# A change to a kernel

A Trainium2 kernel in Tile for eight cores. Each change is traced through the code before it is run; then its result is given, and at the end why.

## The inputs

From the reference program:

~~~python
D_MODEL = 2048
BATCH = 1
SEQ = 512
DEPTH = 2
HEAD_DIM = 128
H_FOX = 6
H_DSA = 6
H_MEM = 4
D_FOX = H_FOX * HEAD_DIM
D_DSA = H_DSA * HEAD_DIM
D_MEMG = H_MEM * HEAD_DIM
D_MIX = D_FOX + D_DSA + D_MEMG
IDX_HEADS = 16
IDX_DIM = 64
INDEX_TOPK = 256
N_MEM = 256
Q_BLOCK = 128
ROPE_THETA = 10000.0
LN_EPS = 1e-5
ALPHA = (2 * DEPTH) ** 0.25
BETA = (8 * DEPTH) ** -0.25
NEG = -1e30
SPLITS = (
    D_FOX, D_FOX, D_FOX, D_FOX, H_FOX,
    D_DSA, D_DSA, D_DSA, D_DSA,
    IDX_HEADS * IDX_DIM, IDX_DIM, IDX_HEADS,
    D_MEMG, D_MEMG,
)
N_IN = sum(SPLITS)
kernel_name = "hybrid_fox_dsa_memory_deepnorm"
_drawn_inputs = setup_float32
def setup_float32(seed: int = 0) -> dict:
    key = jax.random.key(0)
    ks = jax.random.split(key, 8)
    x = jax.random.normal(ks[0], (BATCH, SEQ, D_MODEL), jnp.float32)
    mem = jax.random.normal(ks[1], (BATCH, N_MEM, D_MODEL), jnp.float32)
    w_in = jax.random.normal(ks[2], (DEPTH, D_MODEL, N_IN), jnp.float32) * D_MODEL ** -0.5
    b_forget = 3.0 + 0.5 * jax.random.normal(ks[3], (DEPTH, H_FOX), jnp.float32)
    w_mem_kv = jax.random.normal(ks[4], (DEPTH, D_MODEL, 2 * D_MEMG), jnp.float32) * D_MODEL ** -0.5
    w_out = jax.random.normal(ks[5], (DEPTH, D_MIX, D_MODEL), jnp.float32) * (D_MIX ** -0.5) * BETA
    ln_gain = 1.0 + 0.05 * jax.random.normal(ks[6], (DEPTH, D_MODEL), jnp.float32)
    ln_bias = 0.02 * jax.random.normal(ks[7], (DEPTH, D_MODEL), jnp.float32)
    return {"x": x, "mem": mem, "w_in": w_in, "b_forget": b_forget, "w_mem_kv": w_mem_kv,
            "w_out": w_out, "ln_gain": ln_gain, "ln_bias": ln_bias}
def setup_float32(seed=0):
    import zlib
    import numpy as np
    out = dict(_drawn_inputs(seed))
    spreads = {}
    factors = {'mem': 3.724, 'b_forget': 22.944, 'w_mem_kv': 3.653}
    for name, (base, spread) in spreads.items():
        noise = np.random.default_rng([zlib.crc32(name.encode()), seed]).standard_normal(out[name].shape)
        drawn = base * np.exp(spread * noise) if base else spread * noise
        out[name] = __import__('jax').numpy.asarray(drawn.astype(out[name].dtype))
    for name, factor in factors.items():
        out[name] = (out[name] * factor).astype(out[name].dtype)
    return out
def setup_inputs():
    return {k: jnp.asarray(v).astype(jnp.bfloat16) for k, v in setup_float32(0).items()}
~~~

## The kernel

This version passes the check below.

~~~python
import numpy as np
import ml_dtypes
import concourse.bass as bass
import concourse.tile as tile
from concourse import mybir
BF = mybir.dt.bfloat16
F32 = mybir.dt.float32
ALU = mybir.AluOpType
ACTF = mybir.ActivationFunctionType
AX = mybir.AxisListType
G8 = [list(range(8))]
NEG = -1e30
ALPHA = float((2 * 2) ** 0.25)
EPS = 1e-5
QSCALE = float(128 ** -0.5)
NK = (256, 256, 384, 512)
def input_shard_spec():
    return {}
def _tables():
    def tab(half):
        inv = (np.float32(10000.0) ** (-np.arange(half, dtype=np.float32) / np.float32(half))).astype(np.float32)
        ang = np.arange(512, dtype=np.float32)[:, None] * inv[None, :]
        c, s = np.cos(ang).T, np.sin(ang).T
        return np.concatenate([c, c], 0), np.concatenate([s, s], 0)
    c128, s128 = tab(64)
    c64, s64 = tab(32)
    c64, s64 = np.concatenate([c64, c64], 0), np.concatenate([s64, s64], 0)
    pos = np.arange(512)
    caus = np.where(pos[:, None] >= pos[None, :], 0.0, NEG).astype(np.float32)
    per = np.zeros((8, 128, 3712), np.float32)
    own = np.zeros((8, 128, 130), np.float32)
    for r in range(8):
        dsa = 3 <= r < 6
        per[r, :, 0:512] = c128 if dsa else 1.0
        per[r, :, 512:1024] = s128 if dsa else 0.0
        m = np.zeros((128, 4, 512), np.float32)
        if r < 6:
            m[:] = caus.reshape(4, 128, 512).transpose(1, 0, 2)
        else:
            m[:, :, 256:] = NEG
        if r < 3:
            for t in range(2):
                for part in range(3):
                    per[r, 32 * part + 2 * r + t, 3072 + t * 128:3072 + t * 128 + 128] = -1.0
        if dsa:
            per[r, :, 3328:3456] = np.eye(128, dtype=np.float32)
        per[r, :, 1024:3072] = m.reshape(128, 2048)
        for kh in range(2):
            for hf in range(2):
                p0, q0 = 64 * kh + 32 * hf, 256 * hf + 32 * r
                per[r, p0:p0 + 32, 3456:3712] = caus[q0:q0 + 32, 256 * kh:256 * kh + 256]
        for hf in range(2):
            sl = slice(256 * hf + 32 * r, 256 * hf + 32 * r + 32)
            own[r, :, 32 * hf:32 * hf + 32], own[r, :, 64 + 32 * hf:96 + 32 * hf] = c64[:, sl], s64[:, sl]
        own[r, :, 128], own[r, :, 129] = not dsa, QSCALE * (not dsa)
    bf = ml_dtypes.bfloat16
    return per.reshape(1024, -1).astype(bf), own.reshape(1024, 130)
def _consts():
    rm = np.zeros((128, 128), np.float32)
    r64 = np.zeros((128, 128), np.float32)
    for m in range(64):
        rm[m + 64, m] = -1.0
        rm[m, m + 64] = 1.0
    for b in (0, 64):
        for m in range(32):
            r64[b + m + 32, b + m] = -1.0
            r64[b + m, b + m + 32] = 1.0
    e = np.tile(np.eye(64, dtype=np.float32), (2, 1))
    i1 = np.eye(128, dtype=np.float32)
    hi = np.float32(ml_dtypes.bfloat16(1.0 / QSCALE))
    return np.concatenate([i1, rm, r64, -i1, -hi * i1, -(np.float32(1.0 / QSCALE) - hi) * i1, e], 1).astype(ml_dtypes.bfloat16)
def kernel(tc, ins, outs):
    nc = tc.nc
    x, mem, w_in = ins["x"], ins["mem"], ins["w_in"]
    b_f, w_mem, w_out = ins["b_forget"], ins["w_mem_kv"], ins["w_out"]
    ln_g, ln_b = ins["ln_gain"], ins["ln_bias"]
    out = outs[0]
    per_np, own_np = _tables()
    cst_d = nc.inline_tensor(_consts(), name="cst")
    per_d = nc.inline_tensor(per_np, name="per")
    otab_d = nc.inline_tensor(own_np, name="otab")
    pid = nc.sync.partition_id()
    col_off = nc.sync.snap(256 * pid)
    iq_off = nc.sync.snap(6150 + 128 * pid)
    pid128 = nc.sync.snap(128 * pid)
    ge3 = (pid + 5) // 8
    ge6 = (pid + 2) // 8
    q_off = nc.sync.snap(256 * pid + 2310 * ge3 + 3408 * ge6)
    g_off = nc.sync.snap(2304 + 256 * pid + 2310 * ge3 + 1616 * ge6)
    k_off = nc.sync.snap(768 + 256 * pid + 2310 * ge3)
    m_off = nc.sync.snap(256 * (pid % 2))
    pid32 = nc.sync.snap(32 * pid)
    pe_pid = nc.tensor.partition_id()
    dv_row = nc.vector.snap(32 * nc.vector.partition_id())
    pe_x = nc.tensor.snap(((pe_pid + 2) // 8) * 4096)
    with (
        tc.sbuf_pool(name="cst", bufs=1) as cp,
        tc.sbuf_pool(name="wts", bufs=1) as wp,
        tc.sbuf_pool(name="act", bufs=1) as ap,
        tc.sbuf_pool(name="wk2", bufs=2) as wk,
        tc.sbuf_pool(name="wk3", bufs=3) as wk3,
        tc.psum_pool(name="pmm", bufs=3) as pmm,
        tc.psum_pool(name="pss", bufs=2) as pss,
        tc.psum_pool(name="ppt", bufs=2) as ppt,
        tc.psum_pool(name="pms", bufs=1) as pms,
    ):
        dma = nc.sync.dma_start
        def gather(dsts, srcs, pat="R p f -> S p R f"):
            with tc.collective(replica_groups=G8, shared_outs=list(dsts), sems=len(dsts)) as cc:
                inc = [cc.remote_dma_broadcast_einops(d, s, remote_sem=cc.sems[i], repeat=pat) for i, (d, s) in enumerate(zip(dsts, srcs))]
                for i, d in enumerate(dsts):
                    cc.wait_inc(cc.sems[i], inc[i], acquire=[d])
        def alltoall(dst, src):
            with tc.collective(replica_groups=G8, shared_outs=[dst[:]], sems=1) as cc:
                (rs,) = cc.sems
                inc = cc.remote_dma_broadcast_einops(dst[:], src[:], remote_sem=rs, rearrange="R p S f -> S p R f")
                cc.wait_inc(rs, inc, acquire=[dst[:]])
        def gated(ins_, on):
            if on is not None:
                tc.add_manual_dep(ins_.ins, on.ins.name, mybir.DependencyInfo(mybir.DependencyClass.Sync, mybir.DependencyReason.DATA), reason="dma order")
        vw = lambda a: a.rearrange("(t p) n -> p t n", p=128)
        def load(W, nm, l, on=None):
            wi = w_in[l]
            if nm == "sm":
                t = W[nm] = wp.tile([128, 16, 102], BF, name=f"wsm{l}")
                nc.gpsimd.memset(t[:, :, 80:96], 0.0)
                gated(dma(out=t[:, :, 0:80], in_=vw(w_in[l, :, 7174:7254])), on)
                gated(dma(out=t[:, :, 96:102], in_=vw(w_in[l, :, 3072:3078])), on)
            elif nm == "iq":
                t = W[nm] = wp.tile([128, 16, 128], BF, name=f"wiq{l}")
                gated(dma(out=t[:], in_=vw(w_in[l, :, bass.ds(iq_off, 128)])), on)
            elif nm == "o":
                t = W[nm] = wp.tile([128, 16, 256], BF, name="wo")
                gated(dma(out=t[:], in_=vw(w_out[l, :, bass.ds(col_off, 256)])), on)
            elif nm in "qg":
                t = W[nm] = wp.tile([128, 16, 256], BF, name=f"w{nm}{l}")
                gated(dma(out=t[:], in_=vw(w_in[l, :, bass.ds(q_off if nm == "q" else g_off, 256)])), on)
        def load_kv(W, l, on=None):
            for nm in "kv":
                W[nm] = wp.tile([128, 16, 256], BF, name=f"w{nm}")
            with tc.If(pid < 6) as cmp:
                for d, nm in enumerate("kv"):
                    gated(dma(out=W[nm][:], in_=vw(w_in[l, :, bass.ds(k_off + 768 * d, 256)])), on)
            with cmp.Else():
                for d, nm in enumerate("kv"):
                    gated(dma(out=W[nm][:], in_=vw(w_mem[l, :, bass.ds(m_off + 512 * d, 256)])), on)
        xr = cp.tile([128, 4, 256], BF, name="xr")
        dma(out=xr[:], in_=x[0, :, bass.ds(col_off, 256)].rearrange("(b p) c -> p b c", p=128))
        cst = cp.tile([128, 832], BF, name="cstt")
        dma(out=cst[:], in_=cst_d[:, :])
        ident, rm, r64, nident = (cst[:, i * 128:i * 128 + 128] for i in range(4))
        isq, e2 = cst[:, 512:768], cst[:, 768:832]
        WS = [{}, {}]
        load(WS[0], "sm", 0)
        bfc = cp.tile([128, 2], BF, name="bfc")
        dma(out=bfc[96:102, :], in_=b_f.rearrange("l h -> h l"))
        otab = cp.tile([128, 130], F32, name="otabt")
        lof = otab[:, 128:130]
        dma(out=otab[:], in_=otab_d[bass.ds(pid128, 128), :])
        mrow = ap.tile([32, 2048], BF, name="mrow", tag="yall0")
        dma(out=mrow[:], in_=mem[0, bass.ds(pid32, 32), :])
        per = cp.tile([128, 3712], BF, name="pert")
        cost, sint = per[:, 0:512], per[:, 512:1024]
        mst = per[:, 1024:3072].rearrange("p (b k) -> p b k", b=4)
        flg = per[:, 3328:3456]
        cau2 = per[:, 3456:3712]
        gbc = cp.tile([128, 2, 2], BF, name="gbc")
        gbf = cp.tile([128, 2, 2], F32, name="gbf")
        gbr = cp.tile([128, 2, 256], BF, name="gbr")
        def ln_consts(on):
            for i, src in enumerate((ln_g, ln_b)):
                gated(dma(out=gbc[:, i, :], in_=src[0, bass.ds(col_off, 256)].rearrange("(j p) -> p j", p=128)), on)
                gated(dma(out=gbr[:, i, :], in_=src[1:2, bass.ds(col_off, 256)].to_broadcast([128, 256])), on)
        XM = [cp.tile([128, 2, 16, 256], BF, name=f"XM{hf}") for hf in range(2)]
        XF = [t[:].rearrange("p s t f -> p (s t f)") for t in XM]
        nc.gpsimd.memset(XM[1][:, 1], 0.0)
        bff = cp.tile([128, 2], F32, name="bff")
        nc.vector.tensor_copy(bff[96:102, :], bfc[96:102, :])
        ones6 = cp.tile([128, 1], F32, name="ones6")
        nc.vector.memset(ones6[:], 1.0)
        mhalf = cp.tile([128, 2], F32, name="mhalf")
        nc.vector.memset(mhalf[:], -0.5)
        qbd = cp.tile([128, 8, 128], BF, name="qbd")
        nc.vector.memset(qbd[:], 0.0)
        csp = cp.tile([128, 512], BF, name="csp")
        nc.vector.memset(csp[:], 0.0)
        smo = cp.tile([128, 64], F32, name="smo")
        nc.vector.memset(smo[:], 0.0)
        ORD = [(j, r) for j in range(2) for r in range(8)]
        fr = slice(64, 70)
        T = {}
        def spread(l, hf, xn):
            ps = ppt.tile([128, 2, 256], BF, name="xTps", tag="pt")
            xo = T["xo", l, hf] = ap.tile([128, 2, 256], BF, name=f"xo{l}{hf}")
            for j in range(2):
                for b in range(2):
                    mm = nc.tensor.transpose(ps[:, j, b * 128:b * 128 + 128], xn[:, b, j * 128:j * 128 + 128], ident)
                if l and j == 0:
                    nc.scalar.activation(out=xo[:, j, :], in_=ps[:, j], func=ACTF.Identity, scale=gbf[:, 0, j:j + 1], bias=gbf[:, 1, j:j + 1])
                elif l:
                    nc.vector.tensor_scalar(out=xo[:, j, :], in0=ps[:, j], scalar1=gbf[:, 0, j:j + 1], scalar2=gbf[:, 1, j:j + 1],
                                            op0=ALU.mult, op1=ALU.add)
                elif j == 0:
                    nc.scalar.copy(xo[:, j, :], ps[:, j])
                else:
                    nc.vector.tensor_copy(xo[:, j, :], ps[:, j])
            return mm
        def send(l, hfs):
            gather([XM[hf][:, 0, j * 8:j * 8 + 8, :] for hf in hfs for j in range(2)], [T["xo", l, hf][:, j, :] for hf in hfs for j in range(2)])
        def mem_T():
            ps = ppt.tile([128, 16, 32], BF, name="mTps", tag="pt")
            for j in range(2):
                for r in range(8):
                    nc.tensor.transpose(ps[:, j * 8 + r, :], mrow[:, (2 * r + j) * 128:(2 * r + j) * 128 + 128], ident[0:32, 0:32])
            mo = ap.tile([128, 16, 32], BF, name="mTo", tag="xo10")
            nc.vector.tensor_copy(mo[:], ps[:])
            gather([XM[0][:, 1, j * 8:j * 8 + 8, :].rearrange("p t (r f) -> p t r f", f=32) for j in range(2)],
                   [mo[:, j * 8:j * 8 + 8, :] for j in range(2)], "R p t f -> S p t R f")
        def small(l):
            W = WS[l]
            xw = ap.tile([128, 16, 64], BF, name="xw")
            pk = pss.tile([128, 512], F32, name="pk", tag="s")
            wsm = W["sm"]
            for hf in range(2):
                for j in range(2):
                    nc.vector.tensor_copy(xw[:, j * 8:j * 8 + 8, hf * 32:hf * 32 + 32], XM[hf][:, 0, j * 8:j * 8 + 8, bass.ds(dv_row, 32)])
            for n, (j, r) in enumerate(ORD):
                xs = xw[:, j * 8 + r, :]
                mm = nc.tensor.matmul(pk[0:102, 0:64], wsm[:, 2 * r + j, :], xs, start=n == 0, stop=n == 15, skip_group_check=True)
                if l == 0 and n == 0:
                    gated(dma(out=per[:], in_=per_d[bass.ds(pid128, 128), :]), mm)
                    load(W, "q", l, mm)
                    load(W, "g", l, mm)
                nc.tensor.matmul(pk[0:64, 64:80], xs, wsm[:, 2 * r + j, 64:80], start=False, stop=n == 15, skip_group_check=True)
            ikb = ap.tile([64, 64], BF, name="ikb")
            nc.scalar.copy(ikb[:], pk[0:64, 0:64])
            nc.tensor.matmul(pk[0:64, 128:192], r64[0:64, 0:64], ikb[:], start=True, stop=True, skip_group_check=True)
            ika = ap.tile([64, 64], F32, name="ika")
            nc.vector.tensor_tensor(ika[:], pk[0:64, 0:64], otab[0:64, 0:64], op=ALU.mult)
            ikc = ap.tile([64, 64], F32, name="ikc")
            nc.vector.tensor_tensor(ikc[:], pk[0:64, 128:192], otab[0:64, 64:128], op=ALU.mult)
            nc.vector.tensor_tensor(smo[0:64, :], ika[:], ikc[:], op=ALU.add)
            f6 = slice(96, 102)
            zf = ap.tile([128, 64], F32, name="zf")
            nc.vector.tensor_scalar(out=zf[f6], in0=pk[f6, 0:64], scalar1=bff[f6, l:l + 1], scalar2=None, op0=ALU.add)
            za = ap.tile([128, 64], F32, name="za")
            nc.scalar.activation(out=za[f6], in_=zf[f6], func=ACTF.Abs)
            nc.scalar.activation(out=za[f6], in_=za[f6], func=ACTF.Exp, scale=-1.0)
            nc.scalar.activation(out=za[f6], in_=za[f6], func=ACTF.Ln, bias=1.0)
            nc.vector.scalar_tensor_tensor(out=smo[fr, :], in0=zf[f6], scalar=0.0, in1=za[f6], op0=ALU.min, op1=ALU.subtract)
            sma = T["sma", l] = ap.tile([128, 8, 64], F32, name="sma")
            gather([sma[:]], [smo[:]])
            wsl = ap.tile([128, 8], F32, name="wsl")
            iwv = pk[0:64, 64:80].rearrange("p (j t) -> p t j", t=2)
            for t in range(2):
                nc.vector.tensor_copy(wsl[t * 64:t * 64 + 64, :], iwv[:, t])
            wd = T["wd", l] = ap.tile([128, 8, 64], BF, name="wd")
            nc.vector.tensor_tensor(wd[:], e2.unsqueeze(1).to_broadcast([128, 8, 64]), wsl[:].unsqueeze(2).to_broadcast([128, 8, 64]), op=ALU.mult)
            pi = pss.tile([128, 512], F32, name="pi", tag="s")
            for hf in range(2):
                for n, (j, r) in enumerate(ORD):
                    mm = nc.tensor.matmul(pi[:, hf * 256:hf * 256 + 256], W["iq"][:, 2 * r + j, :], XM[hf][:, 0, j * 8 + r, :],
                                          start=hf == 0 and n == 0, stop=n == 15, skip_group_check=True)
            iqs = ap.tile([128, 8, 2, 32], BF, name="iqs")
            nc.scalar.copy(iqs[:], pi[:].rearrange("p (h s f) -> p s h f", h=2, s=8))
            iqr = T["iqr", l] = ap.tile([128, 8, 64], BF, name="iqr")
            alltoall(iqr, iqs[:].rearrange("p s h f -> p s (h f)"))
        def index(l):
            iqr, sma, wd = (T[n, l] for n in ("iqr", "sma", "wd"))
            pri = pss.tile([128, 512], F32, name="prq", tag="s")
            nc.tensor.matmul(pri[:], r64, iqr[:].rearrange("p s f -> p (s f)"), start=True, stop=True)
            c_, s_ = (otab[:, o:o + 64].unsqueeze(1).to_broadcast([128, 8, 64]) for o in (0, 64))
            ia = wk.tile([128, 8, 64], F32, name="ia", tag="fa")
            nc.vector.tensor_tensor(ia[:], iqr[:], c_, op=ALU.mult)
            ic = wk.tile([128, 8, 64], F32, name="ic", tag="fc")
            nc.vector.tensor_tensor(ic[:], pri[:].rearrange("p (s f) -> p s f", s=8), s_, op=ALU.mult)
            for t in range(2):
                sl = slice(t * 64, t * 64 + 64)
                nc.vector.tensor_tensor(qbd[sl, :, sl], ia[sl], ic[sl], op=ALU.add)
            ki = ap.tile([128, 2, 8, 32], BF, name="ki")
            kiv = sma[0:64].rearrange("p r (h f) -> p h r f", h=2)
            nc.vector.tensor_copy(ki[0:64], kiv)
            nc.scalar.copy(ki[64:128], kiv)
            kif = ki[:].rearrange("p h r f -> p (h r f)")
            psc = pms.tile([128, 512], F32, name="psc", tag="ms")
            for j in range(8):
                p = pss.tile([128, 512], F32, name="pix", tag="s")
                nc.tensor.matmul(p[:], qbd[:, j, :], kif, start=True, stop=True)
                rl = wk.tile([128, 512], BF, name="rl")
                if j % 2 == 0:
                    nc.scalar.activation(out=rl[:], in_=p[:], func=ACTF.Relu)
                else:
                    nc.vector.tensor_scalar(out=rl[:], in0=p[:], scalar1=0.0, scalar2=None, op0=ALU.max)
                for kh in range(2):
                    nc.tensor.matmul(psc[kh * 64:kh * 64 + 64, 0:256], wd[:, j, :], rl[:, kh * 256:kh * 256 + 256],
                                     start=j == 0, stop=j == 7, skip_group_check=True)
            sco = T["sco", l] = ap.tile([128, 256], F32, name="sco")
            nc.vector.tensor_tensor(sco[:], psc[:, 0:256], cau2, op=ALU.add)
        def topk(l):
            sco = T["sco", l]
            srt = ap.tile([128, 128], F32, name="srt")
            wrk = ap.tile([128, 256], F32, name="wrk")
            for it in range(16):
                nc.vector.max(out=srt[:, it * 8:it * 8 + 8], in_=sco[:] if it == 0 else wrk[:])
                if it < 15:
                    nc.vector.match_replace(out=wrk[:], in_to_replace=srt[:, it * 8:it * 8 + 8],
                                            in_values=sco[:] if it == 0 else wrk[:], imm_value=-3e38)
            oth = ap.tile([64, 128], F32, name="oth")
            nc.vector.tensor_copy(oth[:], srt[64:128, :])
            mx = ap.tile([64, 128], F32, name="mx")
            nc.vector.tensor_tensor(mx[:], srt[0:64, :], oth[:, ::-1], op=ALU.max)
            thr = ap.tile([128, 1], F32, name="thr")
            thm = ap.tile([64, 1], F32, name="thm")
            nc.vector.tensor_reduce(out=thm[:], in_=mx[:], axis=AX.X, op=ALU.min)
            for kh in range(2):
                nc.vector.tensor_scalar(out=thr[kh * 64:kh * 64 + 64, :], in0=thm[:], scalar1=-1e29, scalar2=None, op0=ALU.max)
            mb = ap.tile([128, 256], BF, name="mb")
            nc.vector.tensor_scalar(out=mb[:], in0=sco[:], scalar1=thr[:], scalar2=NEG, op0=ALU.is_lt, op1=ALU.mult)
            mall = T["mall", l] = ap.tile([128, 8, 256], BF, name="mall")
            gather([mall[:]], [mb[:]])
        def decay(l):
            lf = wk.tile([128, 2, 8, 32], F32, name="lf", tag="fc")
            nc.scalar.copy(lf[fr], T["sma", l][fr].rearrange("p r (h f) -> p h r f", h=2))
            cum = wk.tile([128, 512], F32, name="cum", tag="fa")
            nc.vector.tensor_tensor_scan(out=cum[fr], data0=ones6[fr].to_broadcast([6, 512]), data1=lf[fr].rearrange("p h r f -> p (h r f)"),
                                         initial=0.0, op0=ALU.mult, op1=ALU.add)
            nc.scalar.copy(csp[fr, :], cum[fr])
            res = wk.tile([128, 512], F32, name="res", tag="fc")
            nc.vector.tensor_tensor(res[fr], cum[fr], csp[fr, :], op=ALU.subtract)
            mdb = ap.tile([128, 512], BF, name="mdb")
            nc.scalar.copy(mdb[fr], res[fr])
            nc.scalar.copy(csp[0:6, :], mdb[fr])
            nc.vector.tensor_tensor(res[fr], res[fr], mdb[fr], op=ALU.subtract)
            nc.scalar.copy(csp[32:38, :], res[fr])
        def proj(l, hf, what):
            W = WS[l]
            X = XM[hf]
            tb = lambda t: t[:, 256 * hf:256 * hf + 256].unsqueeze(1).to_broadcast([128, 2, 256])
            v2 = lambda t: t.rearrange("p (h f) -> p h f", h=2)
            def mms(nm, own):
                p = pmm.tile([128, 512], F32, name=f"p{nm}", tag="mm")
                for h in range(2):
                    for n, (j, r) in enumerate(ORD):
                        c = (j * 8 + r) * 256
                        rhs = X[:, 0, j * 8 + r, :] if own else XF[hf][:, c:c + 4352][:, bass.ds(pe_x, 256)]
                        mm = nc.tensor.matmul(p[:, h * 256:h * 256 + 256], W[nm][:, 2 * r + j, h * 128:h * 128 + 128], rhs,
                                              start=h == 0 and n == 0, stop=n == 15, skip_group_check=True)
                return p, mm
            if what == 'q':
                qT = T["q", l, hf] = ap.tile([128, 2, 512], BF, name=f"qT{hf}")
                p, mm = mms("q", True)
                if l == 0 and hf == 0:
                    load_kv(W, 0, mm)
                if l == 0:
                    load(WS[1], ("sm", "q")[hf], 1, mm)
                qb = wk.tile([128, 512], BF, name="qb")
                nc.scalar.mul(qb[:], p[:], QSCALE)
                pr_ = pmm.tile([128, 512], F32, name="pqr", tag="mm")
                nc.tensor.matmul(pr_[:], rm, qb[:], start=True, stop=True)
                qa = wk.tile([128, 512], F32, name="qa", tag="fa")
                nc.vector.scalar_tensor_tensor(out=v2(qa[:]), in0=v2(p[:]), scalar=QSCALE, in1=tb(cost), op0=ALU.mult, op1=ALU.mult)
                qc = wk.tile([128, 512], F32, name="qc", tag="fc")
                nc.vector.tensor_tensor(v2(qc[:]), v2(pr_[:]), tb(sint), op=ALU.mult)
                nc.vector.tensor_tensor(qT[:, 0, :], qa[:], qc[:], op=ALU.add)
                for i in range(2):
                    nc.tensor.matmul(p[:], isq[:, i * 128:i * 128 + 128], qb[:], start=False, stop=i == 1, skip_group_check=True)
                nc.scalar.activation(out=qT[:, 1, :], in_=p[:], func=ACTF.Copy, scale=lof[:, 1:2])
            if what == 'g':
                gs = T["g", l, hf] = ap.tile([128, 512], BF, name=f"gs{hf}")
                p, mm = mms("g", True)
                if l == 0:
                    load(WS[1], ("iq", "g")[hf], 1, mm)
                th = wk.tile([128, 512], F32, name="th", tag="fa")
                nc.scalar.activation(out=th[:], in_=p[:], func=ACTF.Tanh, scale=0.5)
                nc.vector.scalar_tensor_tensor(out=gs[:], in0=th[:], scalar=1.0, in1=p[:], op0=ALU.add, op1=ALU.mult)
            if what == 'k':
                kT = T["k", l, hf] = ap.tile([128, 512], BF, name=f"kT{hf}")
                p, mm = mms("k", False)
                if hf == 0:
                    load(W, "o", l, mm)
                    if l == 0:
                        ln_consts(mm)
                kb = wk.tile([128, 512], BF, name="kb", tag="qb")
                nc.scalar.copy(kb[:], p[:])
                pr_ = pmm.tile([128, 512], F32, name="pkr", tag="mm")
                nc.tensor.matmul(pr_[:], rm, kb[:], start=True, stop=True)
                ka = wk.tile([128, 512], F32, name="ka", tag="fa")
                nc.vector.tensor_tensor(v2(ka[:]), v2(p[:]), tb(cost), op=ALU.mult)
                kc = wk.tile([128, 512], F32, name="kc", tag="fc")
                nc.vector.tensor_tensor(v2(kc[:]), v2(pr_[:]), tb(sint), op=ALU.mult)
                nc.vector.tensor_tensor(kT[:], ka[:], kc[:], op=ALU.add)
                if hf == 0:
                    kL = T["kl", l] = ap.tile([128, 512], BF, name="kL")
                    nc.tensor.matmul(p[:], nident, kb[:], start=False, stop=True, skip_group_check=True)
                    nc.scalar.activation(out=kL[:], in_=p[:], func=ACTF.Copy, scale=lof[:, 0:1])
            if what == 'v':
                V = T["v", l, hf] = ap.tile([128, 2, 256], BF, name=f"V{hf}")
                p, mm = mms("v", False)
                if l == 0 and hf == 1:
                    load_kv(WS[1], 1)
                vb = wk.tile([128, 512], BF, name="vb", tag="qb")
                nc.scalar.copy(vb[:], p[:])
                pvt = ppt.tile([128, 2, 256], BF, name="pvt", tag="pt")
                for h in range(2):
                    for st in range(2):
                        nc.tensor.transpose(pvt[:, st, h * 128:h * 128 + 128], vb[:, h * 256 + st * 128:h * 256 + st * 128 + 128], ident)
                nc.scalar.copy(V[:], pvt[:])
        def attend(l, hf):
            qT, gs, mall, kL = T["q", l, hf], T["g", l, hf], T["mall", l], T["kl", l]
            yT = ap.tile([128, 512], BF, name=f"yT{hf}")
            yp = pms.tile([128, 512], F32, name="yp", tag="ms")
            for bb in range(2):
                b = 2 * hf + bb
                nk = NK[b]
                nkt = nk // 128
                for h in range(2):
                    rows = slice(h * 256 + bb * 128, h * 256 + bb * 128 + 128)
                    h2 = slice(h * 256, h * 256 + 256)
                    S = (pmm if h else pss).tile([128, 512], F32, name="S", tag="mm" if h else "s")
                    def acc(sl, a, k, first=False, last=False):
                        nc.tensor.matmul(S[sl], a, k, start=first, stop=last, skip_group_check=True)
                    full = slice(None)
                    acc((full, slice(0, nk)), per[:, 3072 + h * 128:3200 + h * 128], csp[:, 0:nk], first=True)
                    m0, m1 = ((0, 256), (128, 256), (256, 384), (256, 512))[b]
                    acc((full, slice(m0, m1)), ident, mst[:, b, m0:m1])
                    acc((full, slice(0, 256)), qT[:, 0, rows], T["k", l, 0][:, h2])
                    acc((full, slice(0, 256)), qT[:, 1, rows], T["k", l, 0][:, h2])
                    acc((full, slice(0, 256)), qT[:, 0, rows], kL[:, h2])
                    if hf:
                        acc((full, slice(256, nk)), qT[:, 0, rows], T["k", l, 1][:, h * 256:h * 256 + nk - 256])
                    for kh in range(1 + hf):
                        n = min(256, (b + 1) * 128 - kh * 256)
                        o = kh * 64 + hf * 32
                        for i in range(4):
                            acc((slice(i * 32, i * 32 + 32), slice(kh * 256, kh * 256 + n)), flg[:, o:o + 32], mall[:, 4 * bb + i, 0:n], last=True)
                    nm = wk3.tile([128, 1], F32, name="nm")
                    nc.vector.tensor_reduce(out=nm[:], in_=S[:, 0:nk], axis=AX.X, op=ALU.max, negate=True)
                    P = wk3.tile([128, 512], BF, name="P")
                    sm = wk3.tile([128, 1], F32, name="sm")
                    nc.scalar.activation(out=P[:, 0:nk], in_=S[:, 0:nk], func=ACTF.Exp, bias=nm[:], accum_out=sm[:])
                    ri = wk3.tile([128, 1], F32, name="ri")
                    nc.vector.reciprocal(ri[:], sm[:])
                    D = wk3.tile([128, 128], BF, name="D")
                    nc.vector.tensor_scalar(out=D[:], in0=ident, scalar1=ri[:], scalar2=0.5 / ALPHA, op0=ALU.mult, op1=ALU.mult)
                    PT = ppt.tile([128, 4, 128], F32, name="PT", tag="pt")
                    for kt in range(nkt):
                        nc.tensor.matmul(PT[:, kt, :], P[:, kt * 128:kt * 128 + 128], D[:], start=True, stop=True)
                    PTs = wk3.tile([128, 4, 128], BF, name="PTs")
                    nc.scalar.copy(PTs[:, 0:nkt], PT[:, 0:nkt])
                    for kt in range(nkt):
                        nc.tensor.matmul(yp[:, rows], T["v", l, kt // 2][:, kt % 2, h * 128:h * 128 + 128], PTs[:, kt, :],
                                         start=kt == 0, stop=kt == nkt - 1, skip_group_check=True)
                    nc.vector.tensor_tensor(yT[:, rows], yp[:, rows], gs[:, rows], op=ALU.mult)
            yall = T["y", l, hf] = ap.tile([128, 8, 512], BF, name=f"yall{hf}")
            gather([yall[:]], [yT[:]])
        def outp(l, hf):
            W, yall, xo = WS[l], T["y", l, hf], T["xo", l, hf]
            z = (pms if hf else pmm).tile([128, 512], F32, name="z", tag="ms" if hf else "mm")
            zb = [z[:, b * 256:b * 256 + 256] for b in range(2)]
            for b in range(2):
                for j in range(2):
                    nc.tensor.matmul(zb[b][:, j * 128:j * 128 + 128], xo[:, j, b * 128:b * 128 + 128], ident,
                                     start=b == 0 and j == 0, stop=False, skip_group_check=True)
            T["z", l, hf] = zb
            for b in range(2):
                for h in range(2):
                    for r in range(8):
                        o = h * 256 + b * 128
                        nc.tensor.matmul(zb[b], yall[:, r, o:o + 128], W["o"][:, 2 * r + h, :],
                                         start=False, stop=h == 1 and r == 7, skip_group_check=True)
        def stats(l, hf, on=None):
            zb = T["z", l, hf]
            st = ap.tile([128, 12], F32, name=f"st{hf}")
            for b in range(2):
                gated(nc.vector.bn_stats(out=st[:, b * 6:b * 6 + 6], in_=zb[b]), on)
            sta = ap.tile([128, 8, 12], F32, name=f"sta{hf}")
            gather([sta[:]], [st[:]])
            T["sta", l, hf] = sta
        def norm(l, hf):
            zb, sta = T["z", l, hf], T["sta", l, hf]
            mv = ap.tile([128, 2, 2], F32, name=f"mv{hf}")
            for b in range(2):
                agg = nc.vector.bn_aggr(out=mv[:, b, :], in_=sta[:, :, b * 6:b * 6 + 6])
            var = ap.tile([128, 2], F32, name=f"var{hf}")
            nc.vector.tensor_scalar(out=var[:], in0=mv[:, :, 1], scalar1=EPS / (ALPHA * ALPHA), scalar2=None, op0=ALU.add)
            rs = ap.tile([128, 2], F32, name=f"rs{hf}")
            nc.gpsimd.tensor_tensor(rs[:], var[:], mhalf[:], op=ALU.pow)
            if l == 0:
                nmr = ap.tile([128, 2], F32, name=f"nmr{hf}")
                nc.vector.scalar_tensor_tensor(out=nmr[:], in0=mv[:, :, 0], scalar=-1.0, in1=rs[:], op0=ALU.mult, op1=ALU.mult)
                xn = T["xn", hf] = ap.tile([128, 2, 256], BF, name=f"xn{hf}")
                nc.vector.tensor_scalar(out=xn[:, 1, :], in0=zb[1], scalar1=mv[:, 1, 0:1], scalar2=rs[:, 1:2], op0=ALU.subtract, op1=ALU.mult)
                nc.scalar.activation(out=xn[:, 0, :], in_=zb[0], func=ACTF.Identity, scale=rs[:, 0:1], bias=nmr[:, 0:1])
                return
            if hf:
                T["out0"](agg)
            fin = wp.tile([128, 2, 8, 256], BF, name=f"fin{hf}", tag=("wq0", "wg0")[hf])
            fo = ap.tile([128, 2, 256], BF, name=f"fo{hf}", tag=f"xn{hf}")
            t = ap.tile([128, 2, 256], F32, name=f"ft{hf}", tag=f"ft{hf}")
            for b in range(2):
                nc.vector.scalar_tensor_tensor(out=t[:, b, :], in0=zb[b], scalar=mv[:, b, 0:1], in1=gbr[:, 0, :], op0=ALU.subtract, op1=ALU.mult)
            for b in range(2):
                nc.vector.scalar_tensor_tensor(out=fo[:, b, :], in0=t[:, b, :], scalar=rs[:, b:b + 1], in1=gbr[:, 1, :], op0=ALU.mult, op1=ALU.add)
            gather([fin[:, b] for b in range(2)], [fo[:, b, :] for b in range(2)])
            def store(on):
                for b in range(2):
                    r0 = (2 * hf + b) * 128
                    gated(nc.sync.dma_start(out=out[0, r0:r0 + 128, :], in_=fin[:, b].rearrange("p r c -> p (r c)")), on)
            if hf:
                store(None)
            else:
                T["out0"] = store
        for hf in range(2):
            mm = spread(0, hf, xr[:, 2 * hf:2 * hf + 2, :])
        send(0, (0, 1))
        load(WS[0], "iq", 0, mm)
        for l in range(2):
            if l:
                proj(l, 0, "q")
                proj(l, 0, "g")
            small(l)
            if l == 0:
                mem_T()
                proj(l, 0, "q")
                proj(l, 0, "g")
            index(l)
            proj(l, 0, "k")
            proj(l, 0, "v")
            for w in "qgkv":
                proj(l, 1, w)
            decay(l)
            topk(l)
            attend(l, 0)
            outp(l, 0)
            stats(l, 0)
            attend(l, 1)
            if l == 0:
                nc.vector.tensor_copy(gbf[:], gbc[:])
            norm(l, 0)
            if l == 0:
                spread(1, 0, T["xn", 0])
                send(1, (0,))
            outp(l, 1)
            stats(l, 1)
            norm(l, 1)
            if l == 0:
                spread(1, 1, T["xn", 1])
                send(1, (1,))
~~~

## The check

Each version is built for the chip and then run in the instruction-level simulator with its race detector on. The run must end, and the outputs must be finite and agree with the reference within bounds. A version can fail by a data race, a semaphore race, a deadlock, NaN or inf, wrong values, a read of memory that it has not written, or a refusal by the build. The simulator fills memory that was never written with NaN and refuses most reads of bytes that still belong to an earlier tile. Tile gives a tile its slot at its first write; tiles of one tag take their slots in the order in which the code first writes them, while other ready work may be reordered; a deadlock over slots is found when the kernel is built. The race detector takes semaphore waits and drains, with what follows from them, as order. Queue order serves between TensorE's matmuls and transposes, except in the row-tile case below; on another engine it does not order a compute instruction's write after an earlier compute instruction's read, whatever the distance. It also counts as data races, when nothing orders them, two engines on one PSUM bank and 32-partition quadrant, reads included; two matmuls from different row tiles of one tiling mode into one bank and quadrant; and two Pool instructions in which different Q7 cores both read or both write the same 16 partitions, the cores being counted from each operand's start partition. A wait on an engine's compute instruction covers its earlier compute instructions. Most reads of SBUF or PSUM bytes last written under another tensor's name are refused, padding included.

## Change 1, to the kernel above

~~~diff
--- before.py
+++ after.py
@@ -157,7 +157,7 @@
         otab = cp.tile([128, 130], F32, name="otabt")
         lof = otab[:, 128:130]
         dma(out=otab[:], in_=otab_d[bass.ds(pid128, 128), :])
-        mrow = ap.tile([32, 2048], BF, name="mrow", tag="yall0")
+        mrow = cp.tile([32, 2048], BF, name="mrow")
         dma(out=mrow[:], in_=mem[0, bass.ds(pid32, 32), :])
         per = cp.tile([128, 3712], BF, name="pert")
         cost, sint = per[:, 0:512], per[:, 512:1024]
@@ -510,39 +510,40 @@
                 store(None)
             else:
                 T["out0"] = store
-        for hf in range(2):
-            mm = spread(0, hf, xr[:, 2 * hf:2 * hf + 2, :])
-        send(0, (0, 1))
-        load(WS[0], "iq", 0, mm)
-        for l in range(2):
-            if l:
-                proj(l, 0, "q")
-                proj(l, 0, "g")
-            small(l)
-            if l == 0:
-                mem_T()
-                proj(l, 0, "q")
-                proj(l, 0, "g")
-            index(l)
-            proj(l, 0, "k")
-            proj(l, 0, "v")
-            for w in "qgkv":
-                proj(l, 1, w)
-            decay(l)
-            topk(l)
-            attend(l, 0)
-            outp(l, 0)
-            stats(l, 0)
-            attend(l, 1)
-            if l == 0:
-                nc.vector.tensor_copy(gbf[:], gbc[:])
-            norm(l, 0)
-            if l == 0:
-                spread(1, 0, T["xn", 0])
-                send(1, (0,))
-            outp(l, 1)
-            stats(l, 1)
-            norm(l, 1)
-            if l == 0:
-                spread(1, 1, T["xn", 1])
-                send(1, (1,))
+        with tc.block(schedule_with_timeline_sim=True):
+            for hf in range(2):
+                mm = spread(0, hf, xr[:, 2 * hf:2 * hf + 2, :])
+            send(0, (0, 1))
+            load(WS[0], "iq", 0, mm)
+            for l in range(2):
+                if l:
+                    proj(l, 0, "q")
+                    proj(l, 0, "g")
+                small(l)
+                if l == 0:
+                    mem_T()
+                    proj(l, 0, "q")
+                    proj(l, 0, "g")
+                index(l)
+                proj(l, 0, "k")
+                proj(l, 0, "v")
+                for w in "qgkv":
+                    proj(l, 1, w)
+                decay(l)
+                topk(l)
+                attend(l, 0)
+                outp(l, 0)
+                stats(l, 0)
+                attend(l, 1)
+                if l == 0:
+                    nc.vector.tensor_copy(gbf[:], gbc[:])
+                norm(l, 0)
+                if l == 0:
+                    spread(1, 0, T["xn", 0])
+                    send(1, (0,))
+                outp(l, 1)
+                stats(l, 1)
+                norm(l, 1)
+                if l == 0:
+                    spread(1, 1, T["xn", 1])
+                    send(1, (1,))
~~~

### Trace

1. The hunks.
   - Hunk 1: `mrow` leaves `ap` tag `yall0` for `cp.tile([32, 2048], BF, name="mrow")`, an SBUF slot of its own. The load and its reader `mem_T` are unchanged.
   - Hunk 2: the driver, from the first `spread` to the last `send`, is indented under `with tc.block(schedule_with_timeline_sim=True):`. Calls and arguments match line for line. No shape, bank or semaphore is named anew, but the issue order inside may differ.

2. Space: does `mrow` fit as an extra tile? It adds 2048 × 2 = 4096 bytes on every partition.
   - `cp`: xr 2048, cst 1664, otab 544, mrow 4096, per 7424, gbr 1024, XM 2 × 16384 = 32768, qbd 2048, csp 1024, smo 256, and six small tiles of 32 = 192. Sum 53088.
   - `wp`: wsm 2 × 3264, wiq 2 × 4096, wo 8192, wq and wg 4 × 8192, wk and wv 2 × 8192. Sum 72064. `fin` is 8192 and shares `wq0`/`wg0`.
   - `ap`: about 59744. The largest are the two `yall` at 8192, then `mall` 4096; `qT` 2 × 2048 and `ft` 2 × 2048 follow, with `xw` and `sma` at 2048 each. `yall0` stays at 8192 because `yall` sets it.
   - `wk`: (2048 + 2048 + 1024 + 1024) × 2 = 12288. `wk3`: 2400 × 3 = 7200.
   - Total 204384 bytes. The Trainium skill's SBUF page gives about 208 KiB usable, so about 8,400 are left. PSUM stays 3 + 2 + 2 + 1 = 8 banks.

3. Who writes `mrow` before its read? `dma(out=mrow[:], in_=mem[0, bass.ds(pid32, 32), :])` fills all 32 rows by 2048 columns. `mem_T` reads `mrow[:, (2*r+j)*128 : +128]`: from 0:128 at r=0, j=0, through 1024:1152 at r=4, j=0, to 1920:2048 at r=7, j=1. All lies inside, under the same name. `ident[0:32, 0:32]` starts at partition 0 as `mrow` does.

4. Does any slot pass from a tile written before the block to one written inside? Formerly `yall0` would have: `mrow` first, `yall` of `attend(0, 0)` next. Hunk 1 removes that. The others written before the block are xr, cst, wsm0, bfc, otab, bff, ones6, mhalf, qbd, csp, smo and the memset half of XM[1]. Each has its own name in a bufs=1 pool; `wsm0` and `wsm1` differ by `l`. No later tile shares a tag with one of them.
   - `per`, `gbc`, `gbf` and `gbr` are created before the block but first written inside, before their readers: `per` in `small(0)`, `gbc`/`gbr` in `ln_consts` at `proj(0, 0, "k")`, `gbf` before `norm(0, 0)`. Each `gated` edge runs between two instructions inside the block.

5. Can reordering close a circle over slots? Within a tag, first writes keep code order. Tag `ms` (one slot) runs psc, yp(hf 0), yp(hf 1), z(hf 1), then psc of layer 1. psc ends at `sco`, yp at its last `yT` multiply, z at `norm(0, 1)`. Each release needs only instructions earlier in code than the next tile's first write.
   - Tag `mm` (three slots): z(hf 0) stays from `outp(0, 0)` to `norm(0, 0)`, across `attend(0, 1)`, whose S tiles with h=1 rotate through the other two. S(h=1) is freed by its exp.
   - Tag `s` runs pk, pi, prq, eight pix, S. pk is freed after `wsl`, earlier in code than prq. So the earliest unfinished instruction can always be given its slot; the circle does not close.

6. Can ready matmuls be reordered so that a `start` clears another group's bits? By the Trainium skill's PSUM page, a first_mm clears the whole bank on the written quadrants.
   - `yp`: block h=0 has `start=kt == 0` on columns 0:128, h=1 on 256:384. Would the second start fall inside the first group? `yT[:, rows] = yp[:, rows] * gs` is a VectorE read of that bank between them. Tile serializes any same-bank pair of two engines, so the h=1 matmuls stay behind the read, which waits for all h=0 matmuls.
   - `psc`: the groups at partitions 0:64 and 64:128 occupy different quadrants, so neither start reaches the other.
   - `S`: the first `acc` covers 0:nk with start; every later one overlaps it in bytes, so it stays first. The rest only add.

7. Banks where one start covers only some of the columns: `pk`, `pi`, the `mms` tiles and `z`.
   - `pk`: the start writes 0:64 and the neighbour writes 64:80 with `start=False`, disjoint bytes. Could the neighbour become ready first? It needs `wsm` columns 64:80 and `xs`; the start needs 0:102 and the same `xs`. `xs` comes from `xw`, behind the gather and VectorE copies, while the `wsm` loads are issued before the block. Both become ready with `xs`, and the start is earlier in code.
   - `pk[0:64, 128:192]` with start needs `ikb`, a ScalarE read of the bank, which follows all accumulating matmuls.
   - `pi`: hf=0 reads XM[0], hf=1 reads XM[1]. In layer 1 XM[0] is sent by `send(1, (0,))` and XM[1] later by `send(1, (1,))`, so hf=1 is not ready earlier. In layer 0 one collective waits in list order, hf 0 first.
   - `mms`: both h read the same X and the same weight tile, ready at once.
   - `z`: the four identity matmuls read `xo`, complete since `spread`, long before `outp`. The `yall` matmuls wait for a gather.
   No tie between ready matmuls remains: two TensorE instructions on one bank of a tile get queue order from Tile.

8. Collectives. All eight cores build one program; only register values such as `pid` differ, so any new order of gathers is the same on every core. Each gather still waits on its own `cc.sems[i]` with `acquire`. Hunk 2 removes no wait.

9. `tc.If(pid < 6)` in `load_kv` now stands inside the block. Its contents are scheduled as one unit. `W[nm]` is created before the If and both branches write all of it, so proj "k" has a full tile on either branch. For layer 1 the writes into `wk`/`wv` follow the last layer-0 readers, `proj(0, 1, "k")` and `"v"`, in code, so the tag order holds.

10. Cross-engine reuse with a new order: csp, smo, qbd and XM are rewritten in layer 1 after their layer-0 readers. Those pairs go through tracked tiles, so reordering cannot drop them. `dv_row`, `pe_x` and the other snapped registers are set before the block and never rewritten.

11. Weighing. No certain fault was found: space has about 8,400 bytes to spare, the tag that crossed into the block is gone, and the operations are unchanged. The riskiest point is the order of disjoint-column matmuls in one bank (`pk`, `pi`, `z`), which would give wrong values if it changed; the queue order that two TensorE instructions on one bank of a tile get closes it. Next is a slot deadlock, closed by tag order in step 5. A pass is forecast.

Verdict before the run: it passes the check (chance of passing: 66 in 100).

### Result

The version passed the check.

## Why change 1 passed

A near version deadlocked:

~~~text
concourse.bass_interp.DeadlockException: Deadlock detected!
Tile yall0_925 (needed by I-926, InstRemoteDMABroadcastHostgenTriggerAnt from kernel.py::109) is waiting for a slot of tag 'yall0' (without tag= or offset=, a tile's tag is its name) of pool 'act' (bufs=1); all of that tag's slots are held by mrow_139.
If the tiles on a line above must be live at the same time, raise bufs= for their tag or give some of them another tag.
Core 0, ins I-928, InstRemoteDMABroadcastHostgenTriggerAnt from kernel.py::110 deadlocked waiting for instruction I-926, InstRemoteDMABroadcastHostgenTriggerAnt from kernel.py::109 to complete in instruction I-928
[cut]
~~~

From that version to this one:

~~~diff
--- before.py
+++ after.py
@@ -158,5 +158,5 @@
         lof = otab[:, 128:130]
         dma(out=otab[:], in_=otab_d[bass.ds(pid128, 128), :])
-        mrow = ap.tile([32, 2048], BF, name="mrow", tag="yall0")
+        mrow = cp.tile([32, 2048], BF, name="mrow")
         dma(out=mrow[:], in_=mem[0, bass.ds(pid32, 32), :])
         per = cp.tile([128, 3712], BF, name="pert")
~~~

The place most likely to break was the one SBUF slot that would have been first written before the block and needed again inside it. In the near version that slot is tag `yall0` of pool `act` (bufs=1): `mrow` is loaded into it before `with tc.block(schedule_with_timeline_sim=True):`, and the next tile of the tag is `yall` of `attend(0, 0)`, written by its gather inside the block. The message names exactly that: `yall0_925` waits for a slot of tag `yall0`, "all of that tag's slots are held by mrow_139".

The two versions differ in one line. `mrow = cp.tile([32, 2048], BF, name="mrow")` gives `mrow` its own slot, so `yall0` is empty when the block needs it and is then passed only between tiles written inside. The 4096 bytes fit, since the build accepted them.

The rule, that a slot held by a tile written before such a block and used inside it is not freed for another tile inside it, is inferred from the message and this one-line pair. In the kernel before the change the same sharing passed because no block boundary stood between `mrow`'s load and `yall`'s first write. How the build handles the boundary internally is not printed.

On a chip. No chip run of this version is shown, and a pass in the simulator leaves that open.

The trace in hindsight. Step 4 decided it: it asked whether a slot passes from a tile written before the block to one inside, named `yall0`, and found no other. Step 2's sums (`cp` 53088, `wp` 72064) recount correctly. Step 5 holds for the tags it lists, `ms`, `mm` and `s`, whose tiles are all first written inside the block; its argument from code order would not have covered `yall0` in the near version, where `mem_T`'s reads of `mrow` also come earlier in code than `yall`, and it deadlocked. Code order inside the block is not enough when the holder was written outside. Step 7 is false in "the `wsm` loads are issued before the block" for layer 1: `wsm1` is loaded inside it, by `load(WS[1], ("sm", "q")[hf], 1, mm)` in `proj(0, 0, "q")`. It is also false in "one collective waits in list order, hf 0 first": `cc.wait_inc` executes nothing and holds no engine, and each buffer's readers wait for that buffer's own count, so the list order does not make XM[0] ready before XM[1].

To carry over. When code is moved into a `tc.block(schedule_with_timeline_sim=True)`, list every bufs=1 tag whose first tile is written before the block and whose next tile is written inside it; such a tag can deadlock the build.
